# A change to a kernel

A Trainium2 kernel in raw Bass. Each change is traced through the code before it is run; then its result is given, and at the end why.

## The inputs

From the reference program:

~~~python
D_MODEL = 1024
BATCH = 1
SEQ = 512
DEPTH = 1
HEAD_DIM = 64
ATT_GROUPS = ((128, 1), (512, 4), (2048, 16))
HEADS_PER_GROUP = 4
N_ATT_HEADS = HEADS_PER_GROUP * len(ATT_GROUPS)
ATT_WIDTH = N_ATT_HEADS * HEAD_DIM
ATT_MERGED = HEADS_PER_GROUP * HEAD_DIM
BLK = 128
POOL_WINDOWS = (2, 4, 8, 16)
POOL_GROUP_WIDTH = 3 * D_MODEL // 16
POOL_WIDTH = POOL_GROUP_WIDTH * len(POOL_WINDOWS)
D_FF = 4 * D_MODEL
N_IN = 3 * ATT_WIDTH + POOL_WIDTH + 2 * D_MODEL
NORM_EPS = 1e-6
ALIBI_MAX_BIAS = 8.0
RET_W = 3 * D_MODEL // 8
RET_HEADS = RET_W // HEAD_DIM
HGRN_W = 3 * D_MODEL // 8
HGRN_HEADS = HGRN_W // HEAD_DIM
HGRN_DK = HEAD_DIM
GLA_W = D_MODEL // 4
GLA_HEADS = GLA_W // HEAD_DIM
GLA_DK = HEAD_DIM // 2
GLA_QK = GLA_HEADS * GLA_DK
GLA_GATE_RANK = 16
GLA_TAU = 16.0
D_MIX = RET_W + HGRN_W + GLA_W
CHUNK = 64
ROPE_BASE = 10000.0
EPS = 1e-6
F_MIN = 1e-30
N_GROUPS = 4
EXPERTS_PER_GROUP = 8
N_EXPERTS = N_GROUPS * EXPERTS_PER_GROUP
TOP_K_INNER = 2
N_MOD = 6
def setup_inputs(seed=0):
    out = dict(first_inputs(seed))
    for name, value in second_inputs(seed + 1).items():
        if name != "x":
            out[name + "_2"] = value
    return out
def setup_inputs(seed=0):
    import zlib
    import numpy as np
    out = dict(_drawn_inputs(seed))
    spreads = {}
    factors = {'norm_mix_g': 3.695,
     'norm_mlp_g': 2.948,
     'norm_mix_2': 6.343,
     'norm_ffn_2': 4.684,
     'ret_norm_2': 8.0,
     'hgrn_norm_2': 8.0,
     'gla_ba_2': 7.512,
     'gla_norm_2': 8.0,
     'router_group_b_2': 35.589,
     'router_expert_b_2': 22.605,
     'norm_final_2': 8.824}
    for name, (base, spread) in spreads.items():
        noise = np.random.default_rng([zlib.crc32(name.encode()), seed]).standard_normal(out[name].shape)
        drawn = base * np.exp(spread * noise) if base else spread * noise
        out[name] = jnp.asarray(drawn.astype(out[name].dtype))
    for name, factor in factors.items():
        out[name] = (out[name] * factor).astype(out[name].dtype)
    return out
~~~

## The kernel

This version passes the check below. Parts that the changes do not touch are left out, as marked.

~~~python
import numpy as np
import concourse.bass as bass
from concourse import mybir
from contextlib import ExitStack
F32 = mybir.dt.float32
F32R = mybir.dt.float32r
I32 = mybir.dt.int32
U32 = mybir.dt.uint32
ACT = mybir.ActivationFunctionType
ALU = mybir.AluOpType
AX = mybir.AxisListType
P = 128
S = 512
D = 1024
NC = S // P
KD = D // P
EPS = 1e-6
UNIT = 2048
NU_A, NU_V, NU_B, NU_C, NU_D, NU_E, NU_F, NU_G = 3, 1, 6, 2, 1, 13, 4, 32
# ... lines 20 to 27 left out
H0 = G0 + NU_G
NU_H, NU_I, NU_J, NU_K = 4, 4, 8, 4
I0 = H0 + NU_H
# ... lines 31 to 57 left out
HALF = D // 2
KP = 6
def build(nc, t):
    ctx = ExitStack()
    with ctx:
# ... lines 63 to 71 left out
        VH = es("v_high", [P, KD, S], F32R)
        VL = es("v_low", [P, KD, S], F32R)
        UH = es("u_high", [P, KD, S], F32R)
        UL = es("u_low", [P, KD, S], F32R)
# ... lines 76 to 80 left out
        X = sb("x", [P, NC, D])
        IDN = sb("ident", [P, P])
        COLS = sb("cols", [P, 72])
# ... lines 84 to 89 left out
        PS = ctx.enter_context(nc.psum_tensor("ps", [P, 8, 512], F32))
# ... lines 91 to 117 left out
        ACC = ar(9216, 6144)
# ... lines 119 to 122 left out
        MROW = ar(7168, 1024).rearrange("p (x n) -> p x n", x=2)
# ... lines 124 to 155 left out
        WR, WRA, WRB = [ar(o, 288).rearrange("p (k n) -> p k n", k=KD) for o in (15872, 16160, 16896)]
# ... lines 157 to 161 left out
        XTR = EXPF[:, 20480:22528].rearrange("p (b k n) -> p b k n", b=2, k=KD)
# ... lines 163 to 217 left out
        norm_sq, norm_rs, norm_xn, norm_tr, norm_ft, norm_hi, norm_lo = [
# ... lines 219 to 228 left out
        def norm_act(act, j, ks, gain=None):
            for k in ks:
                act.wait_ge(norm_tr, KD * j + k + 1)
                src = PS[:, norm_bank(j, k), :]
                if gain is not None:
                    act.activation(UH[:, k, :], src, ACT.Copy, scale=COLS[:, gain + k:gain + k + 1]).then_inc(norm_hi, 1)
                else:
                    act.activation(UH[:, k, :], src, ACT.Identity, scale=MODC[:, 8 + k:9 + k], bias=MODC[:, k:k + 1]).then_inc(norm_hi, 1)
        RS_MIX = 4 * NC
        def norm_pool_chunk(pool, j, c):
            pool.wait_ge(norm_sq, NC * j + c + 1)
            pool.tensor_scalar(SS[:, c:c + 1], SS[:, c:c + 1], 1.0 / D, EPS, ALU.mult, ALU.add).then_inc(norm_rs, 1)
            pool.wait_ge(norm_rs, 2 * (NC * j + c) + 1)
            pool.tensor_tensor(SS[:, 4 + c:5 + c], SS[:, c:c + 1], COLS[:, 60:61], ALU.pow).then_inc(norm_rs, 1)
        def norm_pe_chunks(pe, j):
            for c in range(NC):
                pe.wait_ge(norm_xn, NC * j + c + 1)
                for k in range(KD):
# ... lines 247 to 257 left out
        def norm_dve(dve, j, gain=None):
            for k in range(KD):
                dve.wait_ge(norm_hi, KD * j + k + 1)
                src, hi = PS[:, norm_bank(j, k), :], UH[:, k, :].bitcast(F32)
                if gain is not None:
                    dve.scalar_tensor_tensor(UL[:, k, :], src, COLS[:, gain + k:gain + k + 1], hi, ALU.mult, ALU.subtract).then_inc(norm_lo, 1)
                else:
                    dve.scalar_tensor_tensor(FT[:, k % 2, :], src, MODC[:, 8 + k:9 + k], hi, ALU.mult, ALU.subtract).then_inc(norm_ft, 1)
                    dve.wait_ge(norm_ft, k + 1)
                    dve.tensor_scalar(UL[:, k, :], FT[:, k % 2, :], MODC[:, k:k + 1], None, ALU.add).then_inc(norm_lo, 1)
        def split_hi(act, base, i, s):
# ... lines 269 to 271 left out
            act.activation(WH[:, 1 - s, :], RAW[:, 1 - s, :], ACT.Copy).then_inc(hi_ready, 1)
# ... lines 273 to 289 left out
        def feature(pe, slot, m, mw, width, src, bank, rows=P, kc=KD, norm=None):
            for k in range(kc):
                if norm is not None:
                    pe.wait_ge(norm_lo, KD * norm + k + 1)
                last = three(pe, PS[0:mw, bank, :], wpair(slot, k * width + m * mw, mw, rows),
                             (src[0][0:rows, k, :], src[1][0:rows, k, :]), k == 0, k == kc - 1)
            return last
        def tokens(pe, slot, src, ks, bank, chunk, start, stop, between=None):
            for c in range(NC):
                if between is not None and c == NC - 1:
                    between()
                for k in range(4):
                    last = three(pe, PS[:, bank + c, :], (src[0][:, ks + k, P * c:P * c + P], src[1][:, ks + k, P * c:P * c + P]),
# ... lines 303 to 326 left out
        relu_d, sq_d, hid_hi, hid_lo, mo_chunk, mo_add = [sem(x) for x in (
            "relu_done", "square_done", "hid_hi", "hid_lo", "mo_chunk", "mo_add")]
# ... lines 329 to 332 left out
        mod_mm, mod_d, mrow_out = [sem(x) for x in ("mod_mm", "mod_copied", "mod_row_out")]
# ... lines 334 to 384 left out
        def total(p, lev, right):
            n, at = 512 >> lev, 512 - (1024 >> lev)
            x = gated(p)[2] if lev == 0 else TOT[:, min(p, 3), at:at + n]
            return x.rearrange("p (n two) -> p n two", two=2)[:, :, right:right + 1].broadcast_to([P, n // 2, 1 << lev])
# ... lines 389 to 401 left out
        def exps(n):
            return sum(2 * len(steps[m][2]) for m in range(n))
        pieces = ((0, 0, P, 0), (1, 0, 64, 0), (1, 64, P, 1), (2, 0, P, 1), (3, 0, P, 2), (4, 0, 64, 2), (4, 64, P, 3), (5, 0, P, 3))
        def pool_sum(a, r0, r1, g):
            return PODD[r0:r1, a - 1, :] if g % 2 else PEVEN[r0:r1, a, :]
        def st_col(g, q, hh):
            return (24, 32, 40)[g] + 2 * q + hh
        NCONST, NLATE = 2, 3
        @block.sync
        def _(sp):
            sp.dma_start(X[:, 0, :], t["x"][:, 0, :]).then_inc(chunk_in[0], 16)
            sp.dma_start(COLS[:, :], t["cols"]).then_inc(const_in, 16)
            sp.dma_start(X[:, 2, :], t["x"][:, 2, :]).then_inc(chunk_in[2], 16)
            sp.dma_start(IDN[:, :], t["ident"]).then_inc(const_in, 16)
            for s in range(2):
                sp.dma_start(RAW[:, s, :], t["w"][s, :, :]).then_inc(loaded[s], 16)
            sp.dma_start(PINV, t["pool_inv"]).then_inc(late_in, 16)
            sp.dma_start(BIAS, t["bias"]).then_inc(late_in, 16)
            sp.dma_start(ONESB[:, :], t["ones_block"]).then_inc(late_in, 16)
            def stream(base, i, s):
                sp.wait_ge(hi_ready, 2 * i + base + s + 1)
                sp.wait_ge(lo_ready, 2 * i + base + s + 1)
                sp.dma_start(RAW[:, s, :], t["w"][bass.ds(2 * i + base + s + 2, 1), :, :].rearrange("o p n -> p (o n)")).then_inc(loaded[s], 16)
            with sp.Fori(0, (G0 - 2) // 2) as i:
                for s in range(2):
                    stream(0, i, s)
            def mlp(gi):
                for s in range(8):
                    stream(G0 - 2, 4 * gi + s // 2, s % 2)
                    if s < 6:
                        if first(gi) and s < 2:
                            sp.wait_ge(acc_init, 1)
                        else:
                            sp.wait_ge(ada_d, 6 * gi + s - 1)
                        sp.dma_start(ADA[:, s % 2, :], t["w_ada"][bass.ds(6 * gi + s, 1), :, :].rearrange("o p n -> p (o n)")).then_inc(ada_in[s % 2], 16)
            peeled(sp, 4, mlp)
            for n in range(H0, K0):
                stream(0, (n - 2) // 2, n % 2)
# ... lines 440 to 447 stand in the diff
            stream(0, (K0 - 2) // 2, 1)
            sp.wait_ge(ga_mm, 1)
            for j in range(3):
                if j == 2:
                    sp.dma_start(MASK, t["masks"].bitcast(U32)).then_inc(mask_in, 16)
                    sp.wait_ge(ret_a, 4)
                for hh in range(2):
                    sp.dma_start(DT[:, j % 2, hh, :], t["decay"][2 * j + hh, :, :]).then_inc(d_in[j % 2], 16)
            stream(0, K0 // 2, 0)
            def expert_part(b, part, signal):
                w = slice(UNIT * part, UNIT * part + UNIT)
                sp.dma_start(SLOTS[b][:, w], t["w_exp"][b, :, w]).then_inc(signal[b], 16)
            sp.wait_ge(ret_a, 12)
            expert_part(5, 2, dn_in)
            sp.wait_ge(ret_o, 3)
            sp.wait_ge(mrow_out, 16)
            sp.dma_start(GMB, t["mod_row"][0, 0:D].partition_broadcast(P)).then_inc(gm_in, 16)
            sp.wait_ge(pass_o, 3)
            expert_part(1, 1, gu_in)
            stream(0, K0 // 2, 1)
            sp.wait_ge(lvl_s, STEP[1, 8] + 1)
            expert_part(1, 2, dn_in)
            sp.wait_ge(lvl_q, decayed(2, 7))
            sp.wait_ge(lvl_k, behind(2, 7))
            expert_part(6, 2, dn_in)
            sp.wait_ge(hn_lo, 6)
            expert_part(0, 2, dn_in)
            sp.wait_ge(hn_lo, 8)
            def expert_weights(b):
                slot, e = place(b) % RING, t["w_exp"][b, :, :]
                before = place(b) - RING
                if before == OVER_AT:
                    sp.wait_ge(over_step, STEPS * n + 10)
                    before = None
                elif before > OVER_AT:
                    before -= 1
                if b >= RING and before is not None:
# ... lines 485 to 491 left out
            for r, cols in ((1, MODC[:, 0:8]), (2, MODC[:, 8:16])):
                sp.dma_start(cols, t["mod_row"][0, D * r:D * r + D].rearrange("(k p) -> p k", p=P), allow_slow_non_contiguous=True).then_inc(moe_in, 16)
# ... lines 494 to 497 left out
            for h in range(2):
                sp.dma_start(GH[64 * h:64 * h + 64, :], t["mod_row"][0, 3 * D + HALF * h:3 * D + HALF * h + HALF].partition_broadcast(64)).then_inc(moe_in, 16)
# ... lines 500 to 547 left out
        def pt_copy(act, n):
# ... lines 549 to 552 left out
            act.activation(PTB[:, n % 2, 0:nb, :], PS[:, 2:4, :].rearrange("p b (c n) -> p (b c) n", c=4)[:, 0:nb, :],
                           ACT.Copy).then_inc(att_p, 1)
        def pair_out(act, n):
            g, q, cs = steps[n]
            if cs[-1] == NC - 1:
                act.wait_ge(att_o, n + 1)
                src = PS[:, 4 + pair_of(n) % 2, :]
                dst = OT[:, q, g, :]
                if g:
                    src = src.rearrange("p (r i) -> p r i", r=4)
                    dst = dst.rearrange("p (i r) -> p r i", r=4)
                act.activation(dst, src, ACT.Copy).then_inc(att_c, 1)
        @block.scalar
        def _(act):
# ... lines 567 to 571 left out
            act.activation(WH[:, 0, :], RAW[:, 0, :], ACT.Copy).then_inc(hi_ready, 1)
            norm_act(act, 0, range(KD), 0)
            def clear_y(i):
                if i == 0:
                    act.wait_ge(xg_zero, 1)
                act.dma_start(t["y"][2 * P * i:2 * P * i + 2 * P, :].rearrange("(p a) n -> p a n", a=2), ZERO.unsqueeze(1).broadcast_to([P, 2, D])).then_inc(stored, 16)
            for n in range(A0, V0):
                split_hi(act, 0, n // 2, n % 2)
                act.wait_ge(unit_done, n + 1)
                act.activation(PZ[:, 2 * n:2 * n + 2, :], PS[:, 2 * (n % 2):2 * (n % 2) + 2, :], ACT.Copy).then_inc(z_out, 1)
# ... lines 582 to 585 left out
            act.activation(VT[:, :, 0:256], PS[:, 2:4, :].rearrange("p b (c n) -> p (b c) n", c=2), ACT.Copy).then_inc(z_out, 1)
            for n in range(B0, C0):
# ... lines 588 to 590 left out
                if j % 3 == 0:
                    act.activation(QK[:, 2 * j:2 * j + 2, :], PS[:, b:b + 2, :], ACT.Copy).then_inc(z_out, 1)
                else:
                    act.activation(QK[:, 2 * j:2 * j + 2, :].rearrange("p a (r i) -> p a r i", r=4),
                                   PS[:, b:b + 2, :].rearrange("p a (i r) -> p a r i", r=4), ACT.Copy).then_inc(z_out, 1)
            for n in range(C0, D0):
                split_hi(act, 0, n // 2, n % 2)
                if n == C0:
                    act.wait_ge(pooled, 1 + len(pieces))
                    act.activation(VH[:, 0:KP, :], PZ, ACT.Copy).then_inc(pool_hi, 1)
            act.wait_ge(unit_done, D0)
            for c in (0, 2):
                act.activation(VT[:, c:c + 2, 256:768], PS[:, 4 + c:6 + c, :], ACT.Copy).then_inc(z_out, 1)
            hi(act, E0)
            for a in range(KP):
                act.wait_ge(mix_mm, 1) if a < 3 else act.wait_ge(unit_done, E0)
                act.activation(VH[:, a, :], PS[:, a, :], ACT.Copy, scale=COLS[:, 8 + a:9 + a]).then_inc(mix_out, 1)
            def gate_copy(tile):
# ... lines 609 to 612 left out
                act.activation(STAGE[:, tile % 4, :], PS[:, 6 + m, :], ACT.Copy).then_inc(gate_cp, 1)
# ... lines 614 to 643 left out
            def att_high(q):
                act.wait_ge(at_d, q + 1)
                act.activation(ATH[:, q, :], OT[:, q, 0, :], ACT.Copy).then_inc(at_hi, 1)
            def branch_high(k):
                act.wait_ge(mg_d if k < 2 else t2_d, 1 if k < 2 else 2 * (k // 2) + 1)
                act.activation(UH[:, k, :], MG[:, k, :], ACT.Copy).then_inc(mg_hi, 1)
# ... lines 650 to 654 left out
                gate_sigmoid(1, j)
            hi(act, E0 + 11)
            att_high(1)
            hi(act, E0 + 12)
            act.activation(CA[:, :], COLS[:, 24:32], ACT.Sigmoid).then_inc(c_act, 1)
            hi(act, F0)
            for k in range(4):
                branch_high(k)
            for n in range(F0, G0):
                split_hi(act, 0, n // 2, n % 2)
                if n == F0:
                    for k in range(4, KD):
                        branch_high(k)
            squares(act, 1, wo_add, 4)
            norm_act(act, 1, range(KD), 16)
            def mlp(gi):
                for s in range(8):
                    split_hi(act, G0, 4 * gi + s // 2, s % 2)
                    if s < 4:
                        act.wait_ge(unit_done, 8 * gi + G0 + s + 1)
                        act.activation(RL[:, s % 2, :, :], PS[:, 2 * (s % 2):2 * (s % 2) + 2, :], ACT.Relu).then_inc(relu_d, 1)
                        act.wait_ge(sq_d, 4 * gi + s + 1)
                        act.activation(VH[:, 2 * s:2 * s + 2, :], SQ[:, s % 2, :, :], ACT.Copy).then_inc(hid_hi, 1)
                    if final(gi) and s >= 6:
                        half_squares(s - 6)
            def half_squares(h):
                cols = slice(HALF * h, HALF * h + HALF)
                for c in range(NC):
                    act.wait_ge(mo_add, 25 + 4 * h + c)
                    if h or c >= 2:
                        act.wait_ge(br_sq, 8 * h + 2 * c - 3)
                    act.activation(SQO[:, c % 2, :], X[:, c, cols], ACT.Square, scale=D ** -0.5, accum_out=BN[:, h, c:c + 1]).then_inc(br_sq, 1)
                    act.wait_ge(gain_d, 4 * h + c + 1)
                    if h or c >= 2:
                        act.wait_ge(br_sq, 8 * h + 2 * c - 2)
                    act.activation(SQO[:, 2 + c % 2, :], XN[:, c, cols], ACT.Square, scale=D ** -0.5, accum_out=BN[:, 2 + h, c:c + 1]).then_inc(br_sq, 1)
            with act.Fori(0, 3) as gi:
                mlp(gi)
# ... lines 693 to 707 stand in the diff
                    act.wait_ge(trig, 2)
                    act.activation(SINS, TRG[:, 2, :], ACT.Sin, scale=COLS[:, 53:54]).then_inc(trig, 1)
                    act.activation(COS, TRG[:, 3, :], ACT.Sin).then_inc(trig, 1)
                if n % 2:
                    h = (n - H0) // 2
                    act.wait_ge(unit_done, n + 1)
                    for c in (0, 2):
                        act.activation(V2[:, c:c + 2, HALF * h:HALF * h + HALF], PS[:, 4 * h + c:4 * h + c + 2, :], ACT.Copy).then_inc(z2_out, 1)
            act.wait_ge(trig, 4)
            for n in range(I0, J0):
                split_hi(act, 0, n // 2, n % 2)
                act.wait_ge(unit_done, n + 1)
                if n >= I0 + 2:
                    act.wait_ge(g2_out, n - I0 - 1)
                act.activation(SG[:, n % 2, :, :], PS[:, 2 * (n % 2):2 * (n % 2) + 2, :], ACT.Sigmoid).then_inc(gsig, 1)
            for n in range(J0, J0 + 3):
                split_hi(act, 0, n // 2, n % 2)
                act.wait_ge(unit_done, n + 1)
                j = n - J0
                act.activation(RQK[:, 2 * j:2 * j + 2, :], PS[:, 2 * (n % 2):2 * (n % 2) + 2, :], ACT.Copy).then_inc(z2_out, 1)
            for n in range(J0 + 3, J0 + 6):
                split_hi(act, 0, n // 2, n % 2)
                act.wait_ge(unit_done, n + 1)
                j = n - J0 - 3
                act.wait_ge(g2_out, 4)
                if j == 2:
                    act.wait_ge(hf_d, 3)
                act.activation(SG[:, n % 2, :, :], PS[:, 2 * (n % 2):2 * (n % 2) + 2, :], ACT.Sigmoid).then_inc(hsig, 1)
                if j == 2:
                    act.wait_ge(perm_mm, 6)
                act.activation(HK[:, j, :], PS[:, 2 * (n % 2) + 1, :], ACT.Sigmoid, scale=-1.0).then_inc(hsig, 1)
            n = J0 + 6
            split_hi(act, 0, n // 2, n % 2)
            act.wait_ge(unit_done, n + 1)
            act.activation(GQ, PS[:, 0, :], ACT.Copy, scale=float(np.float32(32.0 ** -0.5))).then_inc(z2_out, 1)
            act.activation(GK, PS[:, 1, :], ACT.Copy).then_inc(z2_out, 1)
            n = J0 + 7
            split_hi(act, 0, n // 2, n % 2)
            act.wait_ge(ga_mm, 1)
            act.wait_ge(rope_d, 6)
            act.activation(GA, PS[0:16, 6, :], ACT.Copy).then_inc(z2_out, 1)
            act.wait_ge(unit_done, n + 1)
            act.wait_ge(hf_d, 9)
            act.activation(GT[:, 0, :], PS[:, 7, :], ACT.Identity, bias=COLS[:, 51:52]).then_inc(ga_f, 1)
# ... lines 752 to 759 left out
            def evict(i):
# ... lines 761 to 763 left out
                act.activation(OB, PS[:, 6, :], ACT.Copy).then_inc(hn_sq, 1)
                act.activation(SQT, PS[:, 6, :], ACT.Square).then_inc(hn_sq, 1)
            def root(i):
                act.wait_ge(hn_mm, 2 * i + 1)
                act.activation(RD, PS[:, 7, 0:S:64], ACT.Sqrt, bias=COLS[:, 58:59]).then_inc(hn_rt, 1)
            def high(i):
                act.wait_ge(hn_d, 3 * i + 3)
                act.activation(VH[:, TILE[i], :], G2[:, TILE[i], :], ACT.Copy).then_inc(hn_hi, 1)
# ... lines 772 to 775 left out
            def far_scores(s):
                p, lev = ORDER[s]
                act.wait_ge(lvl_s, s + 1)
                if lev == 7:
                    act.activation(off_scores(p).rearrange("p h (x t) -> p h x t", t=P)[:, :, 0:6:5, :], score_banks(s)[:, :, 0:256].rearrange("p h (x t) -> p h x t", x=2), ACT.Copy).then_inc(lvl_b, 1)
                else:
                    act.activation(off_scores(p)[:, :, 128:640], score_banks(s), ACT.Copy).then_inc(lvl_b, 1)
# ... lines 783 to 802 left out
            def x_first(c):
# ... lines 804 to 806 left out
                act.activation(XTR[:, c % 2, 0:4, :], PS[:, 2 * (c % 2), :].rearrange("p (k n) -> p k n", k=4), ACT.Copy).then_inc(xr_a, 1)
            def square(c):
                act.wait_ge(wo2_add, 5 + c)
                act.activation(H2[:, c, :], X[:, c, :], ACT.Square, scale=D ** -0.5, accum_out=SS[:, c:c + 1]).then_inc(norm_sq, 1)
            def h2_row(c):
                act.wait_ge(norm_rs, RS_MIX + 2 * c + 2)
                act.activation(H2[:, c, :], X[:, c, :], ACT.Copy, scale=SS[:, 4 + c:5 + c]).then_inc(h2_d, 1)
# ... lines 814 to 825 left out
            act.activation(XTR[:, 1, 4:8, :], PS[:, 3, :].rearrange("p (k n) -> p k n", k=4), ACT.Copy).then_inc(xr_a, 1)
# ... lines 827 to 844 left out
            for c in range(NC):
                act.wait_ge(xr_tr, NC + c + 1)
                act.activation(YW[:, c, :].rearrange("p (h n) -> p h n", h=2), PS[:, SUM_BANK[c]:SUM_BANK[c] + 2, :], ACT.Square, scale=D ** -0.5, accum_out=SS[:, c:c + 1]).then_inc(norm_sq, 1)
                act.wait_ge(norm_sq, NC * 3 + c + 1)
                act.activation(SS[:, 4 + c:5 + c], SS[:, c:c + 1], ACT.Sqrt, bias=COLS[:, 58:59]).then_inc(norm_rs, 1)
        @block.vector
        def _(dve):
# ... lines 852 to 873 left out
            for a in range(KP):
                dve.wait_ge(mix_out, a + 1)
                dve.scalar_tensor_tensor(VL[:, a, :], PS[:, a, :], COLS[:, 8 + a:9 + a], VH[:, a, :].bitcast(F32),
# ... lines 877 to 880 left out
            for n, (g, q, cs) in enumerate(steps):
# ... lines 882 to 884 left out
                if g == 0:
# ... lines 886 to 891 left out
                    else:
                        for hh in range(2):
                            last = dve.scalar_tensor_tensor(sums[:, hh, :, :], PS[:, hh, :].rearrange("p (c k) -> p c k", c=2), 0.125,
                                                            tab[:, hh, :].unsqueeze(1).broadcast_to([P, 2, 256]), ALU.mult, ALU.add)
                            link.inc(last)
                        link.wait()
                else:
# ... lines 899 to 901 left out
                    for hh in range(2):
                        last = dve.scalar_tensor_tensor(sums[:, hh, :, :], PS[:, hh, :].rearrange("p (c k) -> p c k", c=4), 0.125,
                                                        tab[:, hh, :].unsqueeze(1).broadcast_to([P, NC, P]), ALU.mult, ALU.add)
# ... lines 905 to 924 left out
            dve.tensor_tensor(WT, TOP.unsqueeze(2).broadcast_to(every), minus_max, ALU.subtract).then_inc(stat, 1)
# ... lines 926 to 929 left out
            dve.tensor_tensor(WT, WT, NORM.unsqueeze(2).broadcast_to(every), ALU.mult).then_inc(stat, 1)
# ... lines 931 to 982 left out
            for n in range(F0, G0):
                split_lo(dve, 0, n // 2, n % 2)
                if n == F0:
                    for k in range(4, KD):
                        branch_low(k)
                if n % 2:
                    h = (n - F0) // 2
                    for c in range(NC):
# ... lines 991 to 994 left out
                        xs = X[:, c, HALF * h:HALF * h + HALF]
# ... lines 996 to 999 left out
            dve.tensor_tensor(CA[:, :], CA[:, :], COLS[:, 24:32], ALU.mult).then_inc(c_act, 1)
# ... lines 1001 to 1003 left out
            def mlp(gi):
                for s in range(8):
# ... lines 1006 to 1012 left out
                    if s < 6:
# ... lines 1014 to 1018 left out
                        part = ACC[:, UNIT * (s % 3):UNIT * (s % 3) + UNIT]
                        dve.scalar_tensor_tensor(part, ADA[:, s % 2, :], CA[:, bass.ds(2 * gi + s // 3, 1)], part,
                                                 ALU.mult, ALU.add).then_inc(ada_d, 1)
                    if s in (5, 7):
                        h = (s - 5) // 2
                        for c in range(NC):
# ... lines 1025 to 1028 left out
                            xs = X[:, c, HALF * h:HALF * h + HALF]
                            dve.tensor_tensor(xs, xs, PS[:, 4 * (1 - h) + c, :], ALU.add).then_inc(mo_add, 1)
                            if final(gi) and h:
                                gained(1, c)
                                if c:
                                    scaled(c - 1, slice(0, D))
# ... lines 1035 to 1038 left out
            def gained(h, c):
                cols = slice(HALF * h, HALF * h + HALF)
                dve.wait_ge(mo_add, 25 + 4 * h + c)
# ... lines 1042 to 1046 left out
            scaled(3, slice(0, HALF))
            scaled(3, slice(HALF, D))
            dve.wait_ge(mod_mm, 1)
            dve.tensor_copy(MODC[:, 0:8], PS[:, 0, 0:8]).then_inc(mod_d, 1)
            dve.scalar_tensor_tensor(MODC[:, 8:16], PS[:, 0, 8:16], 1.0, COLS[:, 43:51], ALU.add, ALU.mult).then_inc(mod_d, 1)
            dve.wait_ge(mod_d, 2)
            norm_dve(dve, 2)
            link(dve.tensor_tensor(LBS[:, 0:3], COLS[:, 32:35], COLS[:, 32:35], ALU.subtract))
# ... lines 1055 to 1059 left out
            def angles():
                dve.wait_ge(pos_in, 32)
                link(dve.tensor_copy(TRG[:, 1, :], TRG[:, 0, :].bitcast(I32)))
                link(dve.tensor_scalar(TRG[:, 1, :], TRG[:, 1, :], COLS[:, 52:53], None, ALU.mult))
# ... lines 1064 to 1080 left out
            for n in range(H0, J0 + 3):
                split_lo(dve, 0, n // 2, n % 2)
                if n == H0:
                    final_normed()
                    angles()
                elif n == H0 + 1:
                    lower_bounds()
                if I0 <= n < J0:
# ... lines 1089 to 1091 left out
                    for m in range(2):
                        tile = 2 * (n - I0) + m
                        ins = dve.scalar_tensor_tensor(G2[:, tile, :], PS[:, 2 * (n % 2) + m, :], COLS[:, 35 + tile:36 + tile],
# ... lines 1095 to 1119 left out
            def retention(j):
# ... lines 1121 to 1125 left out
                dve.tensor_tensor(near, PS[:, 0:2, :].rearrange("p h (c s) -> p h c s", c=4), decay[:, :, 0:P].unsqueeze(2).broadcast_to([P, 2, 4, P]), ALU.mult).then_inc(ret_a, 1)
# ... lines 1127 to 1150 left out
            def near_scores(s):
                p, lev = ORDER[s]
                if lev < 0:
# ... lines 1154 to 1157 left out
                    dst, src = diag_scores(p).rearrange("p (i s) -> p i s", i=8), score_banks(s).rearrange("p h n -> p (h n)").rearrange("p (i s) -> p i s", i=8)
                    own = MASK[:, 0, :].unsqueeze(1).broadcast_to([P, 8, P])
                else:
# ... lines 1161 to 1163 left out
                    src = score_banks(s).rearrange("p h n -> p (h n)").rearrange("p (i n two m) -> p i n two m", i=8, two=2, m=m)[:, :, :, 1, :]
                    own = halves(MASK[:, lev + 1, :], lev)[:, :, 1, :].unsqueeze(1).broadcast_to([P, 8, 64 // m, m])
                dve.copy_predicated(dst, own, src).then_inc(lvl_a, 1)
# ... lines 1167 to 1181 left out
            def gated_out(x):
# ... lines 1183 to 1189 left out
                dve.tensor_tensor(TMPK[:, x % 2, :], PS[:, x, :], GMB[:, HALF * h:HALF * h + HALF], ALU.mult).then_inc(wo2_t, 1)
            def added(c):
                dve.wait_ge(wo2_t, 5 + c)
                xs = X[:, c, HALF:D]
# ... lines 1194 to 1199 left out
            def router_weights():
# ... lines 1201 to 1204 left out
                link(dve.scalar_tensor_tensor(A, A, 1.0, COLS[:, 64:72], ALU.add, ALU.mult))
                dve.tensor_tensor(WRA, WR, A.unsqueeze(2).broadcast_to([P, KD, N_LOG]), ALU.mult).then_inc(wr, 1)
                link(dve.tensor_tensor(WRB, WR, B.unsqueeze(2).broadcast_to([P, KD, N_LOG]), ALU.mult))
                dve.tensor_reduce(BWR, WRB.rearrange("p k n -> p n k"), AX.X, ALU.add).then_inc(wr, 1)
            def choose(c0):
# ... lines 1210 to 1222 left out
                dve.tensor_tensor(RS[:, 0:4, cs].rearrange("p g c -> p c g"), GPAD[:, cs, 0:4], GTOP[:, cs, 0:1].broadcast_to([P, 2, 4]), ALU.subtract).then_inc(rt_arg, 1)
                link.wait()
                link(dve.tensor_copy(RS[:, 10, cs], GTI[:, cs, 0]))
                link(dve.tensor_tensor(OHG[:, cs, :], IOTA[:, 0:4].unsqueeze(1).broadcast_to([P, 2, 4]), RS[:, 10, cs].unsqueeze(2).broadcast_to([P, 2, 4]), ALU.is_equal))
                link(dve.tensor_tensor(EIG[:, cs, :, :], LGE[:, cs, :].rearrange("p c (g e) -> p c g e", g=4), OHG[:, cs, :].unsqueeze(3).broadcast_to([P, 2, 4, 8]), ALU.mult))
# ... lines 1228 to 1236 left out
                link(dve.scalar_tensor_tensor(KIDX[:, cs, :], RS[:, 10, cs].unsqueeze(2).broadcast_to([P, 2, 2]), 8.0, KIDX[:, cs, :], ALU.mult, ALU.add))
                chosen = OH.rearrange("p (c k) e -> p c k e", k=2)
                link(dve.tensor_tensor(chosen[:, cs, :, :], IOTA[:, 0:N_EXP].unsqueeze(1).unsqueeze(1).broadcast_to([P, 2, 2, N_EXP]),
                                       KIDX[:, cs, :].unsqueeze(3).broadcast_to([P, 2, 2, N_EXP]), ALU.is_equal))
# ... lines 1241 to 1264 left out
            link.inc(dve.tensor_tensor(BHOT, OH.unsqueeze(2).broadcast_to([P, 8, 2, N_EXP]), TOKC.unsqueeze(3).broadcast_to([P, 8, 2, N_EXP]), ALU.mult))
            dve.wait_ge(route_mm, 1)
            pos = PS[:, 1, 0:160].rearrange("p (c e) -> p c e", e=N_EXP)
            link(dve.tensor_tensor(SLX.rearrange("p (c k) e -> p c k e", k=2), OH.rearrange("p (c k) e -> p c k e", k=2),
                                   pos[:, 0:NC, :].unsqueeze(2).broadcast_to([P, NC, 2, N_EXP]), ALU.mult))
            link(dve.tensor_reduce(SLOT, SLX, AX.X, ALU.add))
            dve.tensor_tensor(JHOT, IOTA.unsqueeze(1).broadcast_to([P, 8, BLOCK]), SLOT.unsqueeze(2).broadcast_to([P, 8, BLOCK]), ALU.is_equal).then_inc(jb_d, 1)
# ... lines 1272 to 1279 left out
            dve.tensor_tensor(SLX, OH, weight.broadcast_to([P, 8, N_EXP]), ALU.mult).then_inc(jb_d, 1)
            dve.wait_ge(route_mm, 2)
            dve.tensor_scalar(IDXG[:, 0:N_EXP], PS[:, 0, 0:N_EXP], COLS[:, 54:55], None, ALU.add).then_inc(idx_d, 1)
            dve.tensor_scalar(IDXS[:, 0:N_EXP], PS[:, 0, N_EXP:2 * N_EXP], COLS[:, 54:55], None, ALU.add).then_inc(idx_d, 1)
# ... lines 1284 to 1286 left out
            def over_counts():
                link(dve.tensor_tensor(NBC, POS[:, NC, :].unsqueeze(2).broadcast_to([P, N_EXP, 7]), T64[:, 1:8].unsqueeze(1).broadcast_to([P, N_EXP, 7]), ALU.is_gt))
# ... lines 1289 to 1296 left out
            def over_experts():
                end = ENDB[:, 32:64]
                link(dve.tensor_tensor(ECMP, end[0:1, :].unsqueeze(1).broadcast_to([1, 20, N_EXP]), IOTA[0:1, 0:20].unsqueeze(2).broadcast_to([1, 20, N_EXP]), ALU.is_le))
# ... lines 1300 to 1303 left out
            def over_slots():
                first_block = ENDA[:, 32:64]
                link(dve.tensor_tensor(SLX, OH, first_block.unsqueeze(1).broadcast_to([P, 8, N_EXP]), ALU.mult))
                link.inc(dve.tensor_reduce(STS, SLX, AX.X, ALU.add))
                link(dve.tensor_tensor(GE, SLOT.unsqueeze(2).broadcast_to([P, 8, 7]), T64[:, 1:8].unsqueeze(1).broadcast_to([P, 8, 7]), ALU.is_ge))
# ... lines 1309 to 1314 left out
            def over_onehots():
                link.inc(dve.tensor_tensor(JHOT, IOTA.unsqueeze(1).broadcast_to([P, 8, BLOCK]), SJ.unsqueeze(2).broadcast_to([P, 8, BLOCK]), ALU.is_equal))
                link(dve.tensor_tensor(BONE, IOTA[:, 0:20].unsqueeze(1).broadcast_to([P, 8, 20]), BO.unsqueeze(2).broadcast_to([P, 8, 20]), ALU.is_equal))
                link.inc(dve.tensor_tensor(BHOTO[:, :, 0:2, :], BONE.unsqueeze(2).broadcast_to([P, 8, 2, 20]), TOKC.unsqueeze(3).broadcast_to([P, 8, 2, 20]), ALU.mult))
                dve.tensor_tensor(BHOTO[:, :, 2, :], BONE, weight.broadcast_to([P, 8, 20]), ALU.mult).then_inc(jb_d, 1)
            def over_indices():
                dve.wait_ge(route_mm, 4)
                dve.tensor_scalar(IDXG[:, 32:52], PS[:, 7, 64:84], COLS[:, 54:55], None, ALU.add).then_inc(idx_d, 1)
                dve.tensor_scalar(IDXS[:, 32:52], PS[:, 7, 84:104], COLS[:, 54:55], None, ALU.add).then_inc(idx_d, 1)
                link(dve.tensor_copy(WS[:, 32:52], PS[:, 7, 104:124]))
            spread = [MODC[:, 8 * i:8 * i + 8].rearrange("p (h c) -> p c h", h=2).unsqueeze(3).broadcast_to([P, 4, 2, BLOCK]) for i in range(2)]
# ... lines 1326 to 1409 left out
        def _(pool):
# ... lines 1411 to 1456 left out
            pool.memset(ACC, 0.0).then_inc(acc_init, 1)
            pool.wait_ge(acc_init, 1)
            pool.dma_start(ACC[0:1, :], t["b_ada"]).then_inc(b_in, 16)
# ... lines 1460 to 1466 left out
            for c in range(NC):
# ... lines 1468 to 1473 left out
                pool.tensor_tensor(rs, total_, COLS[:, 60:61], ALU.pow).then_inc(br_rs, 1)
            pool.tensor_tensor(BN[:, 9, :], BN[:, 4, :], COLS[:, 60:64], ALU.pow).then_inc(br_rs, 1)
# ... lines 1476 to 1522 left out
            for c in range(NC):
                pool.wait_ge(wo2_t, c + 1)
                xs = X[:, c, 0:HALF]
                pool.tensor_tensor(xs, xs, TMPK[:, c % 2, :], ALU.add).then_inc(wo2_add, 1)
            def rstd(x):
# ... lines 1528 to 1531 left out
                pool.tensor_tensor(SS[:, 4 + c:5 + c], SS[:, c:c + 1], COLS[:, 60:61], ALU.pow).then_inc(norm_rs, 1)
# ... lines 1533 to 1586 left out
        def _(pe):
# ... lines 1588 to 1598 left out
            for c in range(NC):
                for k in range(KD):
                    tok = slice(P * c, P * c + P)
                    last = three(pe, PS[:, 2 + c // 2, 256 * (c % 2):256 * (c % 2) + 256], (UH[:, k, tok], UL[:, k, tok]),
                                 wpair(V0 % 2, 256 * k, 256), k == 0, k == KD - 1)
# ... lines 1604 to 1611 left out
            for n in range(C0, D0):
                unit_is_in(pe, n)
                for c in range(NC):
                    for k in range(4):
                        kk = 4 * (n - C0) + k
                        last = three(pe, PS[:, 4 + c, :], (UH[:, kk, c:S:4], UL[:, kk, c:S:4]), wpair(n % 2, 512 * k, 512), kk == 0, kk == KD - 1)
# ... lines 1618 to 1698 left out
            def weight_rows(q):
                pe.wait_ge(stat, 9)
                pe.wait_ge(at_d, 1) if q else pe.wait_ge(att_c, 6)
                for g in range(3):
                    for hh in range(2):
                        row = 4 * g + 2 * q + hh
                        last = pe.matmul(PS[64 * hh:64 * hh + 64, 3 + g, :], IDN[:, row:row + 1].broadcast_to([P, 64]), WROW,
# ... lines 1706 to 1722 left out
            for m in range(8):
                if m in (2, 6):
                    pe.wait_ge(t1_d, 4 if m == 2 else 3)
                last = feature(pe, n % 2, m, P, D, AT, (2, 0, 4, 6)[m // 2] + m % 2, P, 2)
# ... lines 1727 to 1729 left out
                h, kh = (n - F0) // 2, (n - F0) % 2
                unit_is_in(pe, n)
                pe.wait_ge(mg_lo, 4 * kh + 4)
                tokens(pe, n % 2, U, 4 * kh, 4 * h, wo_chunk, kh == 0, kh == 1)
            norm_pe_chunks(pe, 1)
            def mlp(gi):
                for s in range(8):
                    unit_is_in(pe, 8 * gi + G0 + s)
                    if s < 4:
                        if s >= 2:
                            pe.wait_ge(sq_d, 4 * gi + s - 1)
                        elif not first(gi):
                            pe.wait_ge(mo_add, 8 * gi - 2 + 2 * s)
                        for m in range(2):
                            last = feature(pe, s % 2, m, P, 256, U, 2 * (s % 2) + m, norm=1 if first(gi) and s == 0 and m == 0 else None)
                        last.then_inc(unit_done, 1)
                    else:
                        h, kh = (s - 4) // 2, s % 2
                        pe.wait_ge(hid_lo, 4 * gi + 2 * kh + 2)
                        pe.wait_ge(sq_d, 4 * gi + 4) if h else None
                        tokens(pe, s % 2, V, 4 * kh, 4 * (1 - h), mo_chunk, kh == 0, kh == 1, first_turn if final(gi) and s == 7 else None)
            def turn(c):
                pe.wait_ge(norm_xn, NC * 2 + c + 1)
                if c == 0:
                    pe.wait_ge(mo_add, 28)
                for k in range(4):
                    last = pe.transpose(PS[:, 4 + k, P * c:P * c + P], XN[:, c, P * k:P * k + P], IDN[:, :])
                    if c == NC - 1:
                        last.then_inc(norm_tr, 1)
            def first_turn():
                turn(0)
            peeled(pe, 4, mlp, both=True)
            turn(1)
            pe.wait_ge(ada_d, 24)
            pe.wait_ge(mo_add, 29)
            for k in range(16):
                last = pe.matmul(PS[:, 0, k:k + 1], ACC[:, P * k:P * k + P], COLS[:, 59:60], start=True, stop=True)
# ... lines 1767 to 1784 stand in the diff
                    last.then_inc(unit_done, 1)
                pe.wait_ge(norm_xn, NC * 3 + 1)
# ... lines 1787 to 1792 stand in the diff
                    if n >= I0:
                        pe.wait_ge(z2_out, n - I0 + 1)
                elif n < J0 + 2:
                    pe.wait_ge(g2_out, n - I0 - 1)
                elif n < J0 + 5:
                    pe.wait_ge(z2_out, 4 + n - J0 - 1)
                if n >= J0 + 5:
                    pe.wait_ge(hq_d, n - J0 - 4)
                    pe.wait_ge(hsig, 2 * (n - J0 - 4))
# ... lines 1802 to 1807 stand in the diff
                                pe.wait_ge(norm_lo, KD * 2 + kk + 1)
                            tok = slice(P * c, P * c + P)
                            last = three(pe, PS[:, 4 * h + c, :], (UH[:, kk, tok], UL[:, kk, tok]), wpair(n % 2, 512 * k, 512), kk == 0, kk == KD - 1)
                else:
                    for m in range(2):
                        last = feature(pe, n % 2, m, P, 256, U, 2 * (n % 2) + m)
                last.then_inc(unit_done, 1)
                if n == J0 + 3:
                    pe.wait_ge(z2_out, 7)
                    pe.wait_ge(pos_in, 32)
                    for a in range(6):
                        if a >= 4:
                            pe.wait_ge(rope_s, a - 3)
                        pe.matmul(PS[:, 4 + a % 4, :], PERM, RQK[:, a, :], start=True, stop=True).then_inc(perm_mm, 1)
            n = J0 + 6
            unit_is_in(pe, n)
            pe.wait_ge(hq_d, 2)
            pe.wait_ge(hsig, 4)
            for m in range(2):
                last = feature(pe, 0, m, P, 256, U, m)
            last.then_inc(unit_done, 1)
            n = J0 + 7
            unit_is_in(pe, n)
            pe.wait_ge(hq_d, 3)
            pe.wait_ge(hsig, 6)
            feature(pe, 1, 0, 16, 16, U, 6).then_inc(ga_mm, 1)
            def mean_square(tile):
                pe.wait_ge(late_in, 16 * NLATE)
                pe.wait_ge(hn_sq, 2 * tile + 2)
                for c in range(NC):
                    last = pe.matmul(PS[:, 7, P * c:P * c + P], SQT[:, P * c:P * c + P], ONESB[:, :], start=True, stop=True)
                last.then_inc(hn_mm, 1)
            def spread_root(tile):
                pe.wait_ge(hn_d, 3 * tile + 1)
                for c in range(NC):
                    for hh in range(2):
                        last = pe.matmul(PS[64 * hh:64 * hh + 64, 7, P * c:P * c + P], RD[:, 2 * c + hh:2 * c + hh + 1].broadcast_to([P, 64]), IDN[:, :], start=True, stop=True)
                last.then_inc(hn_mm, 1)
# ... lines 1846 to 2010 left out
            def router_x(c):
# ... lines 2012 to 2015 left out
                for k in range(KD):
                    last = pe.transpose(PS[:, 2 * (c % 2) + k // 4, P * (k % 4):P * (k % 4) + P], X[:, c, k * P:(k + 1) * P], IDN[:, :])
                last.then_inc(xr_tr, 1)
            def router_logits(c):
                pe.wait_ge(xr_a, c + 1 if c < 3 else 5)
                pe.wait_ge(xr_d, min(c + 1, 3))
                for k in range(KD):
                    last = pe.matmul(PS[:, 4 + c, 0:N_LOG], XTR[:, c % 2, k, :], WRA[:, k, :], start=k == 0, stop=k == KD - 1)
# ... lines 2024 to 2041 left out
            for c in range(NC):
                last = pe.matmul(PS[:, 1, N_EXP * (c + 1):160].rearrange("p (c e) -> p c e", e=N_EXP), ONES,
                                 OHS[:, c, :].unsqueeze(1).broadcast_to([P, NC - c, N_EXP]), start=False, stop=c == NC - 1)
# ... lines 2045 to 2068 left out
            def gate_up(b, slot, x, bank, count):
                pe.wait_ge(xt_cp, 2 * b + 2)
                pe.wait_ge(gu_in[slot], count)
                for k in range(KD):
                    h, c = k // 4, k % 4
                    for g in range(2):
                        last = pe.matmul(PS[BLOCK * g:BLOCK * g + BLOCK, bank, 0:256], XT[:, x, P * c + BLOCK * h:P * c + BLOCK * h + BLOCK],
                                         SLOTS[slot][:, HALF * k + 256 * g:HALF * k + 256 * g + 256], start=k == 0, stop=k == KD - 1)
# ... lines 2077 to 2080 left out
            def down(b, slot, x, count):
# ... lines 2082 to 2085 left out
                for k in range(2):
                    for g in range(2):
                        w = 2 * UNIT + D * k + HALF * g
                        last = pe.matmul(PS[BLOCK * g:BLOCK * g + BLOCK, 5 + x, :], HT[:, x, BLOCK * k:BLOCK * k + BLOCK],
                                         SLOTS[slot][:, w:w + HALF], start=k == 0, stop=k == 1)
# ... lines 2091 to 2097 left out
            def overflow():
# ... lines 2099 to 2101 left out
                with pe.Fori(0, n) as j:
# ... lines 2103 to 2108 left out
                    for k in range(KD):
                        h, c = k // 4, k % 4
                        for g in range(2):
                            last = pe.matmul(PS[BLOCK * g:BLOCK * g + BLOCK, 1, 0:256], XT[:, 1, P * c + BLOCK * h:P * c + BLOCK * h + BLOCK],
                                             SLOTS[OVER_SLOT][:, HALF * k + 256 * g:HALF * k + 256 * g + 256], start=k == 0, stop=k == KD - 1)
# ... lines 2114 to 2117 left out
                    for k in range(2):
                        for g in range(2):
                            w = 2 * UNIT + D * k + HALF * g
                            last = pe.matmul(PS[BLOCK * g:BLOCK * g + BLOCK, 5, :], HT[:, 0, BLOCK * k:BLOCK * k + BLOCK],
                                             SLOTS[OVER_SLOT][:, w:w + HALF], start=k == 0, stop=k == 1)
# ... lines 2123 to 2144 left out
            def sum_rows(c):
                pe.wait_ge(fin_x, c + 1)
                for h in range(2):
                    last = pe.matmul(PS[:, SUM_BANK[c] + h, :], IDN[:, :], X[:, c, HALF * h:HALF * h + HALF], start=False, stop=True)
# ... lines 2149 to 2177 left out
def _square(w, units, h_cols=HALF):
    for h in range(2):
        for kh in range(2):
            units.append(_unit(_rows(w[HALF * kh:HALF * kh + HALF], HALF * h, HALF)))
def _weight_units(t):
# ... lines 2183 to 2189 left out
    for kh in range(2):
        u.append(_unit(_rows(w[HALF * kh:HALF * kh + HALF], 1792, HALF)))
# ... lines 2192 to 2203 left out
    u.append(_unit(_rows(t["w_att_out"][0], 0, D)))
    _square(t["w_out"][0], u)
    for g in range(4):
        for s in range(4):
            u.append(_unit(_rows(t["w_mlp_in"][0], D * g + 256 * s, 256)))
        _square(t["w_mlp_out"][0][D * g:D * g + D], u)
# ... lines 2210 to 2225 left out
def _expert_units(t):
    rows = []
    for e in range(N_EXP):
        gate, up = t["expert_w_gate_2"][0, e], t["expert_w_up_2"][0, e]
        gate_up = np.concatenate([gate[:, :P], up[:, :P], gate[:, P:], up[:, P:]], 1)
        rows.append(np.concatenate([_unit(_rows(gate_up[:HALF], 0, HALF)), _unit(_rows(gate_up[HALF:], 0, HALF)),
                                    _unit(_rows(t["expert_w_down_2"][0, e], 0, D))], 1))
# ... lines 2233 to 2303 left out
def kernel(**inputs):
# ... lines 2305 to 2308 left out
    data["x"] = np.ascontiguousarray(t["x"][0].reshape(NC, P, D).transpose(1, 0, 2))
# ... lines 2310 to 2312 left out
    data["w_ada"] = np.ascontiguousarray(t["w_ada_2"][0].reshape(KD, P, 3, UNIT).transpose(0, 2, 1, 3).reshape(3 * KD, P, UNIT))
# ... lines 2314 to 2318 left out
    data["w_router"] = np.ascontiguousarray(_rows(router, 0, N_LOG).reshape(P, KD, N_LOG))
# ... lines 2320 to 2325 left out
    aps["mod_row"] = nc.dram_tensor("mod_row", [1, 4 * D], F32, kind="Internal").ap()
    aps["gates"] = nc.dram_tensor("gates", [2, P, 8, S], F32, kind="Internal").ap()
    aps["h2"] = nc.dram_tensor("h2", [S, D], F32, kind="Internal").ap()
    aps["y"] = nc.dram_tensor("y", [2 * S, D], F32, kind="Internal").ap()
    aps["out"] = nc.dram_tensor("out", [1, S, D], F32, kind="ExternalOutput").ap()
# ... lines 2331 to 2333 left out
~~~

## The check

Each version is built for the chip and then run in the instruction-level simulator with its race detector on. The run must end, and the outputs must be finite and agree with the reference within bounds. A version can fail by a data race, a semaphore race, a deadlock, NaN or inf, wrong values, a read of memory that it has not written, or a refusal by the build. The simulator fills memory that was never written with NaN and refuses most reads of bytes that still belong to an earlier tile.

## Change 1, to the kernel above

~~~diff
--- before.py
+++ after.py
@@ -440,8 +440,8 @@
                 if n == H0:
                     sp.wait_ge(ada_d, 24)
                     sp.dma_start(TRG[:, 0, :].bitcast(I32), t["positions"].partition_broadcast(P)).then_inc(pos_in, 16)
-                    sp.wait_ge(mod_mm, 3)
                     sp.dma_start(PERM, t["perm"]).then_inc(pos_in, 16)
+                if n == H0 + 2:
                     sp.wait_ge(mod_d, 4)
                     sp.dma_start(t["mod_row"][0, :].rearrange("(x j n) -> j x n", x=2, j=4), MROW[0:P:32, :, :]).then_inc(mrow_out, 16)
             stream(0, (K0 - 2) // 2, 0)
@@ -693,15 +693,14 @@
             mlp(3)
             def mod_rows(x):
                 act.wait_ge(mod_mm, x + 2)
-                act.activation(MROW[:, x, :], PS[:, 1 + x, :], ACT.Copy).then_inc(mod_d, 1)
+                act.activation(MROW[:, x, :], PS[:, 4 + x, :], ACT.Copy).then_inc(mod_d, 1)
             act.wait_ge(mod_d, 2)
-            norm_act(act, 2, range(3))
-            mod_rows(0)
-            norm_act(act, 2, (3,))
-            mod_rows(1)
-            norm_act(act, 2, range(4, KD))
+            norm_act(act, 2, range(KD))
             for n in range(H0, I0):
                 split_hi(act, 0, n // 2, n % 2)
+                if n == H0:
+                    mod_rows(0)
+                    mod_rows(1)
                 if n == H0 + 1:
                     act.wait_ge(lb, 1)
                     act.activation(LBS[:, 3:6], LBS[:, 0:3], ACT.Exp).then_inc(lb, 1)
@@ -1767,18 +1766,12 @@
             last.then_inc(mod_mm, 1)
             turn(2)
             turn(3)
-            for x in range(2):
-                pe.wait_ge(mo_add, 30 + x)
-                for j in range(4):
-                    src = 2 * D + HALF * (4 * x + j)
-                    last = pe.matmul(PS[32 * j:32 * j + 32, 1 + x, :], COLS[:, 59:60].broadcast_to([P, 32]), ACC[:, src:src + HALF], start=True, stop=True)
-                last.then_inc(mod_mm, 1)
             unit_is_in(pe, H0)
             for k in range(4):
                 pe.wait_ge(norm_lo, KD * 2 + k + 1)
                 for c in (0, 3, 1, 2):
                     if k == 0:
-                        pe.wait_ge(mod_d, 2) if c == 0 else pe.wait_ge(mo_add, 32) if c == 3 else pe.wait_ge(mod_d, 2 + c)
+                        pe.wait_ge(mod_d, 2) if c == 0 else pe.wait_ge(mo_add, 29 + c)
                     tok = slice(P * c, P * c + P)
                     last = three(pe, PS[:, c, :], (UH[:, k, tok], UL[:, k, tok]), wpair(H0 % 2, 512 * k, 512), k == 0, False)
                 if k == 3:
@@ -1787,6 +1780,12 @@
                 for c in range(NC):
                     last = pe.transpose(PS[:, 4 + k, P * c:P * c + P], XN[:, c, P * (4 + k):P * (4 + k) + P], IDN[:, :])
                 last.then_inc(norm_tr, 1)
+            for x in range(2):
+                pe.wait_ge(norm_lo, KD * 2 + 5 + x)
+                for j in range(4):
+                    src = 2 * D + HALF * (4 * x + j)
+                    last = pe.matmul(PS[32 * j:32 * j + 32, 4 + x, :], COLS[:, 59:60].broadcast_to([P, 32]), ACC[:, src:src + HALF], start=True, stop=True)
+                last.then_inc(mod_mm, 1)
             for n in range(H0 + 1, J0 + 6):
                 unit_is_in(pe, n)
                 if n < I0 + 2:
@@ -1802,6 +1801,8 @@
                 if n < I0:
                     h, kh = (n - H0) // 2, (n - H0) % 2
                     for c in range(NC):
+                        if n == H0 + 2 and c < 2:
+                            pe.wait_ge(mod_d, 3 + c)
                         for k in range(4):
                             kk = 4 * kh + k
                             if h == 0 and c == 0:
~~~

### Trace

1. The hunks in order.
 - SP: at `n == H0` the line `sp.wait_ge(mod_mm, 3)` before the PERM load goes. The `mod_d` 4 wait and the MROW store move to `n == H0 + 2`.
 - ACT: `mod_rows(x)` reads bank 4+x instead of 1+x. `norm_act(act, 2, ...)` is one call over 8 tiles. Both rows are copied after `split_hi` of H0.
 - PE: the two row-matmul groups leave the place after `turn(3)`. The waits for banks 1 and 2 become `mo_add` 30 and 31.
 - PE: the row groups now stand after the H0 loop, into banks 4 and 5, behind `norm_lo` 21 and 22.
 - PE: unit H0+2 gains `mod_d` 3 and 4 waits before banks 4 and 5.

2. Unit numbers from the sizes: A0=0, V0=3, B0=4, C0=10, D0=12, E0=13, F0=26, G0=30, H0=62, I0=66, J0=70, K0=78. KD*2 is 16, so the third norm's counts run 17 to 24.

3. Banks 0 to 3 in unit H0. The last residual adds (s=7, h=1) read `PS[:, 4 * (1 - h) + c, :]`, that is bank c, and bring `mo_add` to 29+c. PE goes in the order c = 0, 3, 1, 2. Bank 0 waits `mod_d` 2 (DVE has copied its 16 columns) and `mo_add` 29 came earlier. Bank 3 waits 32, bank 1 waits 30, bank 2 waits 31. Row data no longer sits in banks 1 and 2, so the old `mod_d` 3 and 4 waits there have nothing left to protect. These match.

4. Are banks 4 and 5 free when the row matmuls write? The PE loop puts transposes of feature tiles 4 to 7 in banks 4 to 7, tile 4+k after `norm_lo` 17+k. For x=0 the wait is 21: DVE has finished tile 4, and DVE started it only after `norm_hi` 21, ACT's completed read. For x=1, 22 covers tile 5 in bank 5. Meanwhile DVE and ACT can be on banks 6 and 7, which are other banks. The four groups write partitions 32j to 32j+31, one quadrant each, with `start=True`; the Trainium skill's PSUM page gives one zero region per bank and quadrant, so they do not clear each other.

5. Row readers. `mod_mm` is 1 after the column matmuls, then 2 and 3. ACT waits x+2, so 2 for bank 4 and 3 for bank 5. While ACT reads bank 4, PE may write bank 5, a different bank. `mod_d` goes from 2 to 3 and 4. Unit H0+1 has h=0 and writes banks 0 to 3. Unit H0+2 has h=1, c=0 and 1 write banks 4 and 5, after `mod_d` 3 and 4. Banks 6 and 7 need tiles 6 and 7 consumed; unit H0+1 at c=0 waits `norm_lo` through 24. Closed by those counts.

6. Can the new order form a cycle? PE needs `norm_lo` 17 to 20 from DVE, which needs `norm_hi` from ACT, which needs `norm_tr`; tiles 0 to 3 are transposed by the turns. Tiles 4 to 7 follow one by one. ACT then runs the `split_hi` call of unit H0 and waits `mod_mm` 2, which PE reaches after `norm_lo` 21, before unit H0+1. SP at `n == H0 + 2` waits `mod_d` 4 with its stream for unit 64 already issued, and ACT's copies need nothing from SP later than that. DVE's `angles` waits `pos_in` 32, both the position and PERM loads; SP issues both at n=62 without any new wait. No cycle appears.

7. MROW: ACT writes both halves, `mod_d` 4 comes after both, and the SP store waits for it. The store is later than before; later SP waits `mrow_out` 16 before reading `mod_row` into GMB. Whether another tile reuses words 7168 to 8191 in between stands in left-out arena lines.

8. The removed SP wait. Which reads did `mod_mm` 3 finish? The row matmuls read `ACC[:, src:src + HALF]` with src from 2048 to 5632, so ACC columns 2048 to 6143; `mod_mm` 1 covers 0 to 2047. ACC is `ar(9216, 6144)`, an arena slice, and these matmuls are its last printed users. In the old code the line stood directly in front of PERM's load; the MROW store had its own `mod_d` 4 wait, which already implies `mod_mm` 3. So its only own effect was on the PERM write.

9. What orders the PERM write now? SP has `ada_d` 24, reached in s=5 of the last MLP round, and `stream` for n=62, which waits `hi_ready` and `lo_ready` 61, also in the MLP. The preceding position DMA gives no completion order; SP does not wait `pos_in`. So PERM can be written while PE is still in the MLP units, before even `mod_mm` 1. The row matmuls have meanwhile moved later, behind `norm_lo` 21 and 22.

10. Does PERM share bytes with ACC? PERM's definition is left out, so this is not settled by a printed line. The evidence is the guard: TRG's load has `ada_d` 24 alone, and PERM's needed the exact event of ACC's last reads. If PERM lies in ACC's range, nothing orders the DMA write against the PE reads of ACC, nor against the last ones to finish. If it aliases scratch of the norm, `mod_mm` 3 also covered `turn(3)`, and that cover is gone too. No later printed wait on SP replaces it.

11. New early or late readers of ACC otherwise: V2 is written by ACT in unit H0+1 after `mod_rows`, hence after `mod_mm` 3. DVE's writes in `final_normed` and `lower_bounds` are left out.

12. Weighing: PSUM banks, semaphore counts and progress all close. The weak point is the PERM load, stripped of its `mod_mm` 3 wait while the guarded matmuls moved later. The forecast is a data race between that DMA and the PE reads of ACC; the unprinted address of PERM leaves a real chance of a pass, since the wait may have been needless.

Verdict before the run: it fails with a data race (chance of passing: 38 in 100).

### Result

The version passed the check. It also gave the right result on a Trainium2 chip.

## Why change 1 passed

A near version deadlocked:

~~~text
DeadlockException: Deadlock detected!
simulate(): machine quiescent with 12 timeline(s) still parked — deadlock:
  Core 0: ACT waits for SP, SP waits for ACT.
  The program has branches, so an instruction said to be still to come may never run.
  Core 0: ACT is stuck at I-1184 (EventSemaphore, just before kernel.py:272): loaded1 (Sem101) is 496 and must be >= 512. SP I-290 (DMACopy, kernel.py:424) would add 16, but comes 2 instructions after I-287, where SP is stuck; 17 more instructions would add to it.
[cut]
~~~

From that version to this one:

~~~diff
--- before.py
+++ after.py
@@ -441,6 +441,6 @@
                     sp.wait_ge(ada_d, 24)
                     sp.dma_start(TRG[:, 0, :].bitcast(I32), t["positions"].partition_broadcast(P)).then_inc(pos_in, 16)
-                    sp.wait_ge(mod_mm, 3)
                     sp.dma_start(PERM, t["perm"]).then_inc(pos_in, 16)
+                if n == H0 + 2:
                     sp.wait_ge(mod_d, 4)
                     sp.dma_start(t["mod_row"][0, :].rearrange("(x j n) -> j x n", x=2, j=4), MROW[0:P:32, :, :]).then_inc(mrow_out, 16)
~~~

The riskiest point is where SP waits for `mod_d` 4. ACT raises it to 4 in `mod_rows(1)`, which now follows `split_hi` for unit H0 = 62. That call converts the next unit, 63, so it needs unit 63 in slot 1: the 32nd load there, 32 × 16 = 512.

In the near version SP waited `mod_mm` 3 and `mod_d` 4 under `if n == H0:`, before the loop turn that streams unit 63. Its message fits: ACT is stuck with `loaded1` at 496, needing 512, and the supplying DMA, I-290, stands behind SP's stuck I-287. The printed part of the message does not name SP's semaphore, but it says that SP waits for ACT. That is `mod_d`, which ACT raises to 4; `mod_mm` is raised by PE, and `mod_mm` 3 needs no later ACT work: ACT's whole `norm_act` precedes the split.

This version puts `sp.wait_ge(mod_d, 4)` under `if n == H0 + 2:`, after the streams of units 63 and 64. Stream 64 needs `hi_ready` 63, and ACT's split at unit 62 brings it to 64. ACT then gets past the split and copies both rows, and the unit 64 it needs next is already issued.

The rule, from code and message: a queue must issue a load before waiting for work that needs that load. Banks 4 and 5 are kept by `norm_lo` 21 and 22 before the row matmuls and `mod_d` 3 and 4 before unit H0 + 2.

The trace in hindsight. Steps 10 and 12 went wrong. Step 10 took "PERM's needed the exact event of ACC's last reads" as evidence that the two share bytes. A wait standing before a DMA does not show an overlap. The printed `ACC = ar(9216, 6144)` gives only ACC's range, and no printed line puts PERM inside it. Steps 8 and 9 are true: the wait's only own effect was on the PERM write, and without it no printed wait holds that write behind the row matmuls. They describe program order, not need. With no established overlap, the race remained a question and should not have become the forecast. The pass found no race on PERM.

Step 6 reached the right place and correctly found no cycle, but it did not work out why the position matters. Counting `loaded[1]` for unit 63 as 512, and SP's turn for that load, would have shown that `mod_d` 4 at H0 hangs and at H0 + 2 does not.

To carry over. When a producer's signal moves behind a wait for a streamed load, count which load it needs and check that the loading queue issues it before waiting for the signal. A wait removed before a DMA write is a data race with an engine's earlier reads only once the two are shown to share bytes and no other order holds.
